# A change to a kernel

A Trainium2 kernel in raw Bass. Each change is traced through the code before it is run; then its result is given, and at the end why.

## The inputs

From the reference program:

~~~python
D_MODEL = 1024
BATCH = 1
SEQ = 512
DEPTH = 1
GRID_W = 64
CTX_LEN = 256
N_MOD = 6
DIFF_HEADS = 4
DIFF_DH = 64
DIFF_VD = 2 * DIFF_DH
ATTN_WIDTH = DIFF_HEADS * DIFF_VD
HY_WIDTH = D_MODEL - ATTN_WIDTH
HY_ORDER = 2
HY_DIRS = 2
HY_EMB_DIM = 33
HY_BANDS = (HY_EMB_DIM - 1) // 2
HY_FILTER_ORDER = 64
HY_DECAY_TARGET = 1e-2
HY_FAST_DECAY_PCT = 0.3
HY_SLOW_DECAY_PCT = 1.5
Q_COLS = DIFF_HEADS * 2 * DIFF_DH
K_COLS = Q_COLS
V_COLS = ATTN_WIDTH
HY_COLS = (HY_ORDER + 1) * HY_WIDTH
IN_COLS = Q_COLS + K_COLS + V_COLS + HY_COLS
MIX_WIDTH = ATTN_WIDTH + HY_WIDTH
D_FF = 2816
SHORT_CONV = 3
ROPE_BASE = 10000.0
QBLOCK = 128
EPS = 1e-6
F32 = jnp.float32
MEM_LEN = 256
MIX_WIDTH_2 = D_MODEL
HGRN_WIDTH = MIX_WIDTH_2 // 2
MLSTM_WIDTH = MIX_WIDTH_2 - HGRN_WIDTH
HGRN_HEADS = 4
HGRN_HEAD_DIM = HGRN_WIDTH // HGRN_HEADS
MLSTM_HEADS = 4
MLSTM_HEAD_DIM = MLSTM_WIDTH // MLSTM_HEADS
CONV_WIDTH = 5
XATTN_HEADS = 4
XATTN_HEAD_DIM = D_MODEL // XATTN_HEADS
CHUNK = 64
def setup_inputs(seed=0):
    out = dict(first_inputs(seed))
    for name, value in second_inputs(seed + 1).items():
        if name != "x":
            out[name + "_2"] = value
    return out
def setup_inputs(seed=0):
    import zlib
    import numpy as np
    out = dict(_drawn_inputs(seed))
    spreads = {}
    factors = {'norm_mix': 8.0,
     'norm_ffn': 8.0,
     'lam_q1': 8.0,
     'lam_k1': 8.0,
     'lam_q2': 3.715,
     'lam_k2': 24.747,
     'subln': 8.0,
     'hy_conv_b': 8.0,
     'hy_freq': 8.0,
     'hy_norm': 8.0,
     'ffn_conv_b': 8.0,
     'norm_xattn_2': 8.0,
     'norm_mem_2': 7.825,
     'hgrn_norm_2': 2.779,
     'mlstm_conv_b_2': 8.0,
     'mlstm_norm_2': 3.15,
     'norm_mlp_2': 6.518}
    for name, (base, spread) in spreads.items():
        noise = np.random.default_rng([zlib.crc32(name.encode()), seed]).standard_normal(out[name].shape)
        drawn = base * np.exp(spread * noise) if base else spread * noise
        out[name] = __import__('jax').numpy.asarray(drawn.astype(out[name].dtype))
    for name, factor in factors.items():
        out[name] = (out[name] * factor).astype(out[name].dtype)
    return out
~~~

## The kernel

This version passes the check below. Parts that the changes do not touch are left out, as marked.

~~~python
import math
from contextlib import ExitStack
import concourse.bass as bass
from concourse import mybir
import numpy as np
F32 = mybir.dt.float32
I32 = mybir.dt.int32
ALU = mybir.AluOpType
ACT = mybir.ActivationFunctionType
AX = mybir.AxisListType.X
P = 128
D = 1024
L = 512
CTX = 256
MEM = 256
KD = D // P
NT = L // P
HEADS = 4
DH = 64
KEYS = CTX + L
FFT = KEYS // P
HW = 512
HC = HW // P
# ... lines 24 to 40 left out
          ("mlstm_norm_2", 4)]
PCOL = {}
NPAR = 0
for _n, _w in PARAMS:
    PCOL[_n] = (NPAR, NPAR + _w)
    NPAR += _w
CONSTS = [("ident", 128), ("swap", 128), ("neg_t", 4)]
CCOL = {}
NCON = 0
for _n, _w in CONSTS:
# ... lines 51 to 58 stand in the diff
SPECTRA = [(o, c, m) for o in range(2) for c in ("re", "im") for m in range(2)]
def job_plan():
# ... lines 61 to 79 stand in the diff
            j += [f"hy_{HY_STEPS[n]}"]
        if n in STEP_MOD:
# ... lines 82 to 91 stand in the diff
            j += [f"Zre_{o}_{m}", f"Zim_{o}_{m}"]
        j += [f"y_{o}_{m}" for m in range(HC)]
    j += ["norm_hy"]
    j += [f"out_{m}" for m in range(KD)]
    j += ["norm_ffn"]
    for half in range(2):
        a = 2 * FFH[0] * half
        j += [f"up_{n}" for n in range(a, a + 2 * FFH[half])]
        j += [f"down_{n}" for n in range(KD * half, KD * half + KD)]
    j += ["norm_mid", "norm_mix2", "gates"]
# ... lines 102 to 104 left out
    for n, kind in enumerate(slabs2):
# ... lines 106 to 158 left out
def slab_plan():
    s = [(f"mod", n, f"mod_{n}") for n in range(4)]
    s += [("k", 0, "kc_3"), ("q", 0, "q_3"), ("v", 0, f"v_{V_ORDER[-1]}")]
    s += [("hy", n, f"hy_{4 * n + 3}") for n in range(3)]
# ... lines 163 to 179 left out
def split_plan(slab_list):
    return {k: i for i, k in enumerate([(k, n) for k, n, _ in slab_list
                                        if k in SPLIT_KINDS or (k == "in2" and n < IN2_SPLIT) or (k, n) == ("hy", 0)])}
def operand_plan():
    rest = [(n, k) for n in ("hx1", "hc", "mix", "ffn", "hx", "mix2", "mem", "xa", "ao", "mlp") for k in range(KD)]
    return {k: i for i, k in enumerate(rest)}
def norm_plan():
    n = [("norm_x", KD), ("norm_ctx", KD)]
    n += [(f"norm_o_{h}", 1) for h in range(HEADS)]
# ... lines 189 to 212 left out
def two_blocks(nc, io, out_dram):
# ... lines 214 to 220 left out
    with ExitStack() as ctx:
# ... lines 222 to 224 left out
        def sem(name):
            if name not in sems:
                sems[name] = ctx.enter_context(nc.semaphore(name))
            return sems[name]
# ... lines 229 to 253 left out
        def tiles(a, n):
            return arena[:, a:a + n, :]
        def parts(name, a, n):
            return nc.alloc_sbuf_tensor_at(name, [P, n, 512], R32, offset=arena_at + 4 * 512 * a)[:]
        def tile(a):
            return arena[:, a, :]
        def words(a, n):
            k = -(-n // 512)
            return arena[:, a:a + k, :].rearrange("p a b -> p (a b)")[:, 0:n]
        def pc(name, i=0, n=1):
            a = PCOL[name][0] + i
            return par[:, a:a + n]
        def cc(name):
# ... lines 267 to 277 stand in the diff
        Psum_f = [tiles(34, 4), tiles(42, 4)]
        Diff_f = [tiles(38, 4), tiles(52, 4)]
        raw = tiles(34, 4)
        rot_a, rot_b = [tile(38), tile(39)], [tile(42), tile(43)]
        mod_ring = [tile(a) for a in (40, 41, 44, 45)]
        mod_acc = mod_row = [tile(24), tile(33)]
        w4 = words(46, 2048)
        kall = words(46, HEADS * KEYS).rearrange("p (m t) -> p m t", m=HEADS)
        qT = tiles(52, 4)
        hc = words(52, KD * CTX).rearrange("p (k t) -> p k t", k=KD)
        delta = words(56, 2048)
        vall = tiles(56, 6)
        posT, w123 = tile(60), tile(61)
        xin = tiles(0, 8)
        zt = tiles(56, 4)
        mix = tiles(62, 8)
        hx1 = tiles(70, 8)
        Y = tiles(70, 8)
# ... lines 296 to 298 left out
        hb = tile(77)
        sq = [tile(78), tile(79)]
        hyt = [[tile(80), tile(81)], [tile(82), tile(12)]]
        cos, sin = tile(82), tile(83)
        wT = [tiles(66, 3), tiles(80, 3)]
        abuf = [words(8 + 3 * i, 2 * KEYS).rearrange("p (m t) -> p m t", m=2) for i in range(2)]
        obuf = tile(14)
        lam_in = words(80, 4 * DH).rearrange("p (a d) -> p a d", a=4)
        lam_prod = words(81, 2 * DH).rearrange("p (a d) -> p a d", a=2)
# ... lines 308 to 314 stand in the diff
        mix_lo, mix_hi = parts("mix_lo", 62, 8), parts("mix_hi", 46, 8)
        xn, xn_lo, xn_hi = tiles(48, 8), parts("xn_lo", 48, 8), parts("xn_hi", 58, 8)
        xq_in, xq_lo, xq_hi = tiles(58, 8), parts("xq_lo", 58, 8), parts("xq_hi", 48, 8)
        ff_lo, ff_hi = parts("ff_lo", 16, FFH[0]), parts("ff_hi", 32, FFH[0])
        ffa = [tile(28 + n) for n in range(4)]
        hx = tiles(0, 8)
        hx_hi = parts("hx_hi", 62, 8)
        hx_lo = []
        for a, k in ((40, 4), (78, 2), (82, 2)):
# ... lines 324 to 326 left out
        q2, kf, kb, Fc, Gc = (words(a, 2048) for a in (8, 12, 16, 20, 24))
        lff, lfb = words(28, 2048), words(32, 2048)
        AB = [(words(28 + 4 * i, 1024), words(30 + 4 * i, 1024)) for i in range(2)]
        S = [words(36 + 5 * i, 2560) for i in range(2)]
        masks_f = words(54, len(LEVELS) * P).rearrange("p (n t) -> p n t", t=P)
        zbuf, ebuf = [tile(36), tile(37)], [tile(38), tile(39)]
        Vh = tiles(46, 4)
        mix2 = tiles(50, 8)
        mq, mk, Vm = tiles(58, 4), tiles(62, 4), tiles(66, 4)
        wgate = words(44, 1024).rearrange("p (k c) -> p k c", k=KD)
# ... lines 337 to 345 left out
        S2 = [tiles(32, 4), tiles(36, 4)]
        tri = words(40, 2 * P).rearrange("p (d t) -> p d t", d=2)
        mix2_lo, mix2_hi = parts("mix2_lo", 50, 8), parts("mix2_hi", 42, 8)
        memT, hm, kmem = (words(a, KD * MEM).rearrange("p (k t) -> p k t", k=KD) for a in (16, 20, 28))
        hm_lo, hm_hi = (parts(n, a, 4).rearrange("p a c -> p (a c)").rearrange("p (k t) -> p k t", k=KD)
                        for n, a in (("hm_lo", 20), ("hm_hi", 24)))
        vmem = words(32, 2 * D).rearrange("p (t e) -> p t e", t=2)
        qx = tiles(36, 8)
        pT = tiles(44, 2)
# ... lines 355 to 371 left out
        def evicted(eng, name):
            eng.wait_ge(psum_free[jobs[name] % 8], jobs[name] // 8 + 1)
# ... lines 374 to 387 left out
        norm_acc = {"norm_x": 50, "norm_ctx": 51, "norm_hy": 60, "norm_ffn": 80, "norm_mid": 80, "norm_mem": 83, "norm_xa": 83, "norm_mlp": 83, "norm_fin": 83}
# ... lines 389 to 404 left out
        def _(sp):
# ... lines 406 to 432 left out
            load(Kdft, tables["dft_k"].rearrange("(t p) f -> p t f", p=P), "dft_k")
            load(lam_in, io["lam"].partition_broadcast(P).rearrange("p (a d) -> p a d", a=4), "lam")
            load(ctxT, io["ctxT"].rearrange("(k p) t -> p k t", p=P), "ctx")
            load(tiles(82, 2), io["rope"].rearrange("(a p) t -> p a t", p=P), "rope")
# ... lines 437 to 439 left out
            for n in range(3):
                slab("hy", n, io["w_in"], 1536 + 512 * n)
            sp.wait_ge(sem("hx1_whole"), KD)
# ... lines 443 to 445 left out
            done(sp, f"wt_{HEADS - 1}_{NT - 1}_1")
# ... lines 447 to 502 left out
        def _(pe):
            mm = nc.tensor.matmul
# ... lines 505 to 510 left out
            def begin(name):
                assert jobs[name] == nxt[0], (name, jobs[name], nxt[0])
                return open_bank(name)
            def end(ins):
                ins.then_inc(psum_full, 1)
                nxt[0] += 1
            def landed(kind, n):
                s = slabs[kind, n][0]
                pe.wait_ge(w_landed[s % 2], 32 * (s // 2 + 1))
                return W[:, s % 2, :].rearrange("p (k c) -> p k c", k=KD)
            def norm_sum(name, width=L):
                first, n = norms[name]
                ps = begin(name)
                if name in norm_acc:
                    pe.wait_ge(sq_added, sq_count[first + n - 2])
                    mm(ps[:, 0:width], ones[:], tile(norm_acc[name])[:, 0:width], start=True, stop=False)
                    pe.wait_ge(sq_ready, first + n)
                    end(mm(ps[:, 0:width], ones[:], sq[(first + n - 1) % 2][:, 0:width], start=False, stop=True))
                    return
                for k in range(n):
                    pe.wait_ge(sq_ready, first + k + 1)
                    ins = mm(ps[:, 0:width], ones[:], sq[(first + k) % 2][:, 0:width], start=k == 0, stop=k == n - 1)
                    if k < n - 1:
                        ins.then_inc(sq_used, 1)
                end(ins)
            def product(name, w, m, rhs, width=L, kk=KD):
                ps = begin(name)
                for k in range(kk):
                    ins = mm(ps[:, 0:width], w[:, k, P * m:P * m + P], rhs[:, k, 0:width], start=k == 0, stop=k == kk - 1)
                end(ins)
            def split_slab(kind, n):
                pe.wait_ge(w_lo, 2 * split_no[kind, n] + 2)
                s, _, end_ = slab_halves(kind, n)[1]
                k = end_ // 256 if kind == "down" else KD
                return [w[:, 0:end_].rearrange("p (k c) -> p k c", k=k) for w in (high(kind, n), W_lo[:, s, :])]
            def mm3(ps, lh, ll, rh, rl, start, stop):
                mm(ps, lh, rh, start=start, stop=False)
                mm(ps, lh, rl, start=False, stop=False)
                return mm(ps, ll, rh, start=False, stop=stop)
# ... lines 550 to 558 left out
            def split_product(name, w, m, op, x2, width=L, order=range(KD)):
                ps = begin(name)
                c = slice(P * m, P * m + P)
                for n, k in enumerate(order):
                    operand(op, k)
                    ins = mm3(ps[:, 0:width], w[0][:, k, c], w[1][:, k, c], x2[0][:, k, 0:width], x2[1][:, k, 0:width],
                              n == 0, n == KD - 1)
                end(ins)
            def together(banks, wh, wl, x2, ready_hi, ready_lo, done_one, middle=None, at=KD, width=L):
                for k in range(KD):
# ... lines 569 to 571 left out
                    for m, ps in enumerate(banks):
                        mm(ps[:, 0:width], wh(k, m), x2[0][:, k, 0:width], start=k == 0, stop=False)
                        mm(ps[:, 0:width], wl(k, m), x2[0][:, k, 0:width], start=False, stop=False)
                for m, ps in enumerate(banks):
                    for k in range(KD):
                        ready_lo(k)
                        ins = mm(ps[:, 0:width], wh(k, m), x2[1][:, k, 0:width], start=False, stop=k == KD - 1)
                    done_one(ins)
            def first_products(kind, op, x2, width=L, middle=None, at=KD):
                w = split_slab(kind, 0)
                hi, lo = (lambda k, m, w_=w_: w_[:, k, P * m:P * m + P] for w_ in w)
                together([open_bank(f"{kind}_{m}") for m in range(4)], hi, lo, x2,
                         lambda k: pe.wait_ge(x_hi, operand_no[op, k] + 1), lambda k: operand(op, k), end, middle, at, width)
            def modulation(s):
                if s == 0:
                    pe.wait_ge(sem("silu_ready"), 1)
                w = landed("mod", s)
                ps = begin(f"mod_{s}")
                for k in range(KD):
                    ins = mm(ps[0:2, :], silu[:, k, :], w[:, k, :], start=k == 0, stop=k == KD - 1)
                end(ins)
            def modulation_columns(s):
                ps = begin(f"modc_{s}")
                if s in SUMMED_MODS:
                    pe.wait_ge(sem("mod_summed"), s - SUMMED_MODS[0] + 1)
                    for m in range(4):
                        ins = mm(ps[:, 2 * m:2 * m + 1], mod_acc[s % 2][:, P * m:P * m + P], ones[:, 0:1], start=True, stop=True)
# ... lines 599 to 604 left out
                end(ins)
# ... lines 606 to 608 left out
            ps = begin("h1")
            end(mm(ps[0:64, :], w123[0:33, 0:64], posT[0:33, :].rearrange("p (i e) -> p e i", e=2), start=True, stop=True))
            for n in (1, 2):
                pe.wait_ge(sem("sin_done"), n)
                ps = begin(f"h{n + 1}")
                end(mm(ps[0:64, :], w123[0:64, 64 * n:64 * n + 64], hT[n - 1][0:64, :], start=True, stop=True))
                modulation(n - 1)
            pe.wait_ge(sem("sin_done"), 3)
            loaded(pe, "w4")
            for o in range(2):
                for t in range(NT):
                    for d in range(2):
                        ps = begin(f"h4_{o}_{t}_{d}")
                        end(mm(ps[:], hT[2][0:64, P * t:P * t + P], w4[0:64, 512 * (2 * o + d):512 * (2 * o + d) + 512],
                               start=True, stop=True))
# ... lines 624 to 630 stand in the diff
                src = (Psum_f if c == "re" else Diff_f)[o]
                f0 = (256 if c == "im" else 0) + P * m
                for parity in range(2):
                    ps = begin(f"K{'EO'[parity]}{c}_{o}_{m}")
# ... lines 635 to 642 stand in the diff
            for m in range(HEADS):
                split_product(f"kc_{m}", w, m, "hc", (hc_hi, hc_lo), CTX)
            def rotate(c):
                for m in range(HEADS):
                    evicted(pe, f"{c}_{m}")
                    ps = begin(f"{c}rot_{m}")
                    end(mm(ps[:], cc("swap"), raw[:, m, :], start=True, stop=True))
            w = split_slab("q", 0)
            for m in range(HEADS):
                split_product(f"q_{m}", w, m, "hx1", (hx1_hi, hx1_lo))
# ... lines 653 to 655 left out
                    modulation_columns(4 + m // 2)
            w = split_slab("v", 0)
            for n, t in enumerate(V_ORDER):
                if n == 2:
                    rotate("q")
                ps = begin(f"v_{t}")
                op, hi, lo, a = ("hc", hc_hi, hc_lo, P * t) if t < 2 else ("hx1", hx1_hi, hx1_lo, P * (t - 2))
                for k in range(KD):
                    operand(op, k)
# ... lines 665 to 673 stand in the diff
                for n in range(2):
                    ps = begin(f"wt_{h}_{t}_{n}")
                    for c in range(3):
# ... lines 677 to 682 stand in the diff
            for n in range(HEADS * NT + 3):
                if n < HEADS * NT:
                    h, t = divmod(n, NT)
                    for m in (1, 0):
                        for e in range(2):
# ... lines 688 to 719 stand in the diff
                    pe.wait_ge(sem("fold_done"), 2 * (HC * o + c + 1))
                    for t, ps in enumerate(banks):
                        d, h = divmod(t, 2)
                        ins = nc.tensor.transpose(ps[:, P * c:P * c + P], folded[:, c, d, P * h:P * h + P], ident)
                        if c == HC - 1:
                            end(ins)
                loaded(pe, "dft_z")
                for m in range(HC):
                    for d, c in enumerate(("Zre", "Zim")):
                        for t in range(2):
                            evicted(pe, f"zt_{o}_{2 * d + t}")
                        ps = begin(f"{c}_{o}_{m}")
                        f0 = 512 * d + P * m
                        for t in range(2):
                            ins = mm(ps[:], Zdft[:, t, f0:f0 + P], zt[:, 2 * d + t, :], start=t == 0, stop=t == 1)
                        end(ins)
                loaded(pe, "idft")
                for c in range(HC):
                    ps = begin(f"y_{o}_{c}")
                    for d in range(2):
                        for m in range(HC):
# ... lines 741 to 745 left out
                            ins = mm(ps[:, 256 * d:256 * d + 256], Y[:, f, P * c:P * c + P], Bdft[:, f, :], start=m == 0, stop=m == HC - 1)
                    end(ins)
# ... lines 748 to 750 left out
            first_products("out", "mix", (mix_hi, mix_lo), middle=lambda: norm_sum("norm_hy"), at=4)
            w = split_slab("out", 1)
            for m in range(4):
                split_product(f"out_{4 + m}", w, m, "mix", (mix_hi, mix_lo))
            norm_sum("norm_ffn")
# ... lines 756 to 776 left out
            def second_half_product(kind, n, kk, hi, lo, ready):
                w = split_slab(kind, n)
                for c in range(2):
                    ps = begin(f"{kind}_{2 * n + c}")
# ... lines 781 to 785 left out
                    end(ins)
# ... lines 787 to 797 left out
            norm_sum("norm_mid")
            norm_sum("norm_mix2")
            pe.wait_ge(sem("ld_wgate"), 64)
            w = split_slab("in2", 0)
            gates, *banks = [open_bank(name) for name in ["gates"] + [f"hq_{m}" for m in range(HC)]]
            cols = [slice(P * m, P * m + P) for m in range(HC)]
            for k in range(KD):
                pe.wait_ge(x_hi, operand_no["hx", k] + 1)
                ins = mm(gates[:], wgate[:, k, :], hx[:, k, :], start=k == 0, stop=k == KD - 1)
                if k == KD - 1:
                    end(ins)
                for c, ps in zip(cols, banks):
                    mm(ps[:], w[0][:, k, c], hx_hi[:, k, :], start=k == 0, stop=False)
                    mm(ps[:], w[1][:, k, c], hx_hi[:, k, :], start=False, stop=False)
            for c, ps in zip(cols, banks):
                for k in range(KD):
                    operand("hx", k)
                    ins = mm(ps[:], w[0][:, k, c], hx_lo[k], start=False, stop=k == KD - 1)
                end(ins)
            for n, kind in enumerate(["ff", "fb"]):
                w = split_slab("in2", 1 + n)
                for m, c in enumerate(cols):
                    ps = begin(f"{kind}_{m}")
                    for k in range(KD):
                        ins = mm3(ps[:], w[0][:, k, c], w[1][:, k, c], hx_hi[:, k, :], hx_lo[k], k == 0, k == KD - 1)
                    end(ins)
            steps = hgrn_steps()
            def level(hp, lev):
# ... lines 826 to 829 left out
                for e in range(2):
# ... lines 831 to 835 left out
                    if lev == 512:
                        for g in range(2):
                            ps = begin(f"lv_{h}_512_{g}")
                            for c in range(2):
                                j = 2 * g + c
                                ins = mm(ps[:, 256 * c:256 * c + 256], a[:, P * j:P * j + P],
                                         b[:, 256 * (1 - g):256 * (1 - g) + 256], start=True, stop=True)
                            end(ins)
                        continue
                    ps = begin(f"lv_{h}_{lev}")
                    for j in range(NT):
                        o = j ^ 1 if lev == 256 else j
                        ins = mm(ps[:, P * j:P * j + P], a[:, P * j:P * j + P], b[:, P * o:P * o + P], start=True, stop=True)
                    end(ins)
            groups = [[(hp, lev)] for hp in range(2) for lev in [0] + LEVELS]
            groups = groups[:8] + [[(0, 256), (0, 512)]] + groups[8:] + [[(1, 256), (1, 512)]]
            for n, kind in enumerate(["hi", "hg", "mq", "mk", "mv", "mo"]):
                w = landed("in2", 3 + n)
                last = kind == "mo"
                for m in range(HC):
                    if kind in ("hi", "mv"):
                        ps = begin(f"{kind}_{m}")
                        for k in range(KD):
                            ins = mm(ps[:], hx[:, k, P * m:P * m + P], w[:, k, :], start=k == 0, stop=k == KD - 1)
                        end(ins)
                    elif not (last and m >= 2):
                        product(f"{kind}_{m}", w, m, hx)
# ... lines 863 to 866 left out
                if n % 3 == 2:
                    hp = n // 3
                    for e in range(2):
# ... lines 870 to 876 left out
                        ps = begin(f"ho_{h}")
                        for j in range(NT):
                            ins = mm(ps[:], Vh[:, j, P * h:P * h + P], S[e][:, 512 * j:512 * j + 512], start=j == 0, stop=j == NT - 1)
                        end(ins)
                    for e in range(2):
                        if last:
                            product(f"{kind}_{2 + e}", w, 2 + e, hx)
                        norm_sum(f"norm_ho_{2 * hp + e}")
            pe.wait_ge(sem("gate_a"), 2)
            ps = begin("acol")
            for t in range(NT):
                ins = nc.tensor.transpose(ps[:, 64 * t:64 * t + 64], m_a[0:64, P * t:P * t + P], ident[0:64, 0:64])
            end(ins)
# ... lines 890 to 893 left out
            for h in range(HEADS):
                sels = [ident[0:64, 32 * d + h:32 * d + h + 1].to_broadcast([64, P]) for d in range(2)]
                for d, c in enumerate("fb"):
                    ps = begin(f"br_{h}_{c}")
                    end(mm(ps[:], sels[d], m_R[0:64, :], start=True, stop=True))
                for t in range(NT):
                    ps = begin(f"g_{h}_{t}")
                    end(mm(ps[:], mk[:, h, P * t:P * t + P], mq[:, h, :], start=True, stop=True))
                if h:
                    norm_sum(f"norm_mo_{h - 1}")
                for d, c in enumerate("fb"):
                    order = range(NT) if d == 0 else range(NT - 1, -1, -1)
                    for kind in ("num", "den"):
                        ps = begin(f"{kind}_{h}_{c}")
                        for n, j in enumerate(order):
# ... lines 909 to 914 left out
                            ins = mm(ps[:, lo:hi], lhs, S2[d][:, j, lo:hi], start=n == 0, stop=n == NT - 1)
                        end(ins)
                    ps = begin(f"bg_{h}_{c}")
                    end(mm(ps[:], sels[d], m_g[0:64, :], start=True, stop=True))
            first_products("out2", "mix2", (mix2_hi, mix2_lo), middle=lambda: norm_sum(f"norm_mo_{HEADS - 1}"), at=KD - 1)
            norm_sum("norm_mem", MEM)
            w = split_slab("out2", 1)
            for m in range(4):
                split_product(f"out2_{4 + m}", w, m, "mix2", (mix2_hi, mix2_lo))
            first_products("xk", "mem", (hm_hi, hm_lo), MEM)
            w = split_slab("xk", 1)
            for m in range(4):
                split_product(f"xk_{4 + m}", w, m, "mem", (hm_hi, hm_lo), MEM)
            norm_sum("norm_xa")
            for n in range(2):
                w = split_slab("xv", n)
                for t in range(2):
                    ps = begin(f"xv_{n}_{t}")
# ... lines 933 to 935 left out
                    end(ins)
            first_products("xq", "xa", (xq_hi, xq_lo))
            w_xq = split_slab("xq", 1)
# ... lines 939 to 943 left out
            def probs_T(h, t):
                pe.wait_ge(sem("p_ready"), NT * h + t + 1)
                ps = begin(f"xt_{h}_{t}")
                for n in range(2):
                    ins = nc.tensor.transpose(ps[:, P * n:P * n + P], pbuf[t % 2][:, P * n:P * n + P], ident)
                end(ins)
            out3_banks = []
            def out3_high(tiles_):
                w = split_slab("xo", 0)
                if not out3_banks:
                    out3_banks.extend(open_bank(f"out3_{m}") for m in range(4))
                for k in tiles_:
                    pe.wait_ge(x_hi, operand_no["ao", k] + 1)
                    for m, ps in enumerate(out3_banks):
                        for part in w:
                            mm(ps[:], part[:, k, P * m:P * m + P], ao_hi[:, k, :], start=k == 0 and part is w[0], stop=False)
            for n in range(XH * NT + 2):
# ... lines 961 to 963 left out
                if n < XH * NT:
# ... lines 965 to 968 left out
                    ps = begin(f"xs_{h}_{t}")
                    for k in range(2):
                        ins = mm(ps[:, 0:MEM], qx[:, 2 * h + k, P * t:P * t + P], kmem[:, 2 * h + k, :], start=k == 0, stop=k == 1)
                    end(ins)
# ... lines 973 to 975 left out
                if n in XQ_STEPS:
                    m = XQ_STEPS.index(n)
                    split_product(f"xq_{4 + m}", w_xq, m, "xa", (xq_hi, xq_lo))
                if n >= 2:
                    if t == NT - 1:
                        for t in range(NT):
                            evicted(pe, f"xt_{h}_{t}")
                        for e in range(2):
                            ps = begin(f"xo_{h}_{e}")
                            for n_ in range(2):
                                c0 = XD * h + P * e
                                ins = mm(ps[:], vmem[:, n_, c0:c0 + P], pT[:, n_, :], start=n_ == 0, stop=n_ == 1)
                            end(ins)
            out3_high(range(2 * (XH - 1), KD))
            w = split_slab("xo", 0)
            for m, ps in enumerate(out3_banks):
                for k in range(KD):
                    operand("ao", k)
                    ins = mm(ps[:], w[0][:, k, P * m:P * m + P], ao_lo[:, k, :], start=False, stop=k == KD - 1)
                end(ins)
            w = split_slab("xo", 1)
            for m in range(4):
                split_product(f"out3_{4 + m}", w, m, "ao", (ao_hi, ao_lo))
            norm_sum("norm_mlp")
# ... lines 1000 to 1024 left out
            norm_sum("norm_fin")
            assert nxt[0] == NJ
        @block.scalar
        def _(act):
# ... lines 1029 to 1078 left out
            def mod_rows_out(s):
                if s in (2, 3, 8, 9):
                    done(act, f"modc_{s - 2}")
                copy(mod_row[s % 2][0:2, :], f"mod_{s}", PS[jobs[f"mod_{s}"] % 8][0:2, :])
            log_exp_tables()
            mod_rows_out(0)
# ... lines 1085 to 1087 left out
                for i in range(8 * o, 8 * o + 8):
                    t, d = i // 2 % 4, i % 2
                    if i >= 2:
                        evicted(act, f"h4_{(i - 2) // 8}_{(i - 2) // 2 % 4}_{d}")
                    A(dec[i % 2], delta[:, 512 * (2 * o + d):512 * (2 * o + d) + 512], ACT.Exp,
                      scale=neg_taps[:, t:t + 1]).then_inc(sem("dec_ready"), 1)
            def spectrum_out(o, c, m):
                dst = (Kre if c == "re" else Kim)[o]
                copy(dst[:, m, :], f"KE{c}_{o}_{m}", PS[jobs[f"KE{c}_{o}_{m}"] % 8][:])
            mod_rows_out(1)
# ... lines 1098 to 1111 stand in the diff
                spectrum_out(*pair)
            split_w("k", 0)
            for n, (o, c, m) in enumerate(SPECTRA[5:]):
                spectrum_out(o, c, m)
                for k in range(2 * n, 2 * n + 2):
                    act.wait_ge(normed, norms["norm_x"][0] + k + 1)
                    split_x(hx1_hi[:, k, :], hx1[:, k, :], mod[:, k, 0:1])
            for k in range(6, KD):
                act.wait_ge(normed, norms["norm_x"][0] + k + 1)
                split_x(hx1_hi[:, k, :], hx1[:, k, :], mod[:, k, 0:1])
            norm_factor("norm_ctx", CTX)
# ... lines 1123 to 1131 left out
                    free(A(raw[:, m, :], ps[:], ACT.Copy), f"{c}_{m}")
            heads_out("k", 0)
            for m in range(HEADS):
                copy(kall[:, m, 0:CTX], f"kc_{m}", PS[jobs[f"kc_{m}"] % 8][:, 0:CTX])
            split_w("v", 0)
            heads_out("q", 1)
            split_w("hy", 0)
            for t in V_ORDER:
                copy(vall[:, t, :], f"v_{t}", PS[jobs[f"v_{t}"] % 8][:])
            act.wait_ge(sem("rope_done"), 2 * HEADS)
# ... lines 1142 to 1148 stand in the diff
                    if h:
                        done(act, f"o_{h - 1}")
                    copy(wT[n][:, :, P * t:P * t + P], f"wt_{h}_{t}_{n}",
                         PS[jobs[f"wt_{h}_{t}_{n}"] % 8][:, 0:384].rearrange("p (j t) -> p j t", j=3))
            def attention_exp(n):
                h, t = divmod(n, NT)
                act.wait_ge(sem("smax"), n + 1)
                if n >= 2:
                    act.wait_ge(sem("w_ready"), n - 1)
                st = stat[:, n % 2, :]
                for m in (1, 0):
                    if m == 0 and n >= 2:
                        done(act, f"wt_{(n - 2) // NT}_{(n - 2) % NT}_1")
# ... lines 1162 to 1164 left out
                        A(abuf[n % 2][:, m, 384 * e:384 * e + 384], ps[:, 0:384], ACT.Exp, bias=st[:, 6 + m:7 + m],
                          scale=DH ** -0.5, accum_out=st[:, 8 + 2 * m + e:9 + 2 * m + e]).then_inc(
                              psum_free[jobs[name] % 8], 1)
            for n in range(HEADS * NT + 3):
                if n < HEADS * NT:
                    attention_exp(n)
                if 2 <= n < HEADS * NT + 2:
                    weights_out(*divmod(n - 2, NT))
                if n in HY_STEPS:
# ... lines 1174 to 1184 stand in the diff
                for t in range(NT):
                    if o:
                        done(act, "Zim_0_3")
                    copy(zt[:, t, :], f"zt_{o}_{t}", PS[jobs[f"zt_{o}_{t}"] % 8][:])
                if o == 0:
                    for h in range(HEADS):
                        act.wait_ge(normed, sum(norms[f"norm_o_{h}"]))
                        split_x(mix_hi[:, h, :], mix[:, h, :])
            done(act, "Zim_1_3")
# ... lines 1194 to 1508 left out
        def _(dve):
# ... lines 1510 to 1555 left out
            def spectrum_pair(o, c, m):
                name = f"KO{c}_{o}_{m}"
                k = (Kre if c == "re" else Kim)[o]
                evicted(dve, f"KE{c}_{o}_{m}")
                ps = full(dve, name)
                if c == "re":
                    V.tensor_tensor(k[:, 2 + m, :], k[:, m, :], ps[:], ALU.subtract)
                else:
                    V.tensor_tensor(k[:, 2 + m, :], ps[:], k[:, m, :], ALU.subtract)
                free(V.tensor_tensor(k[:, m, :], k[:, m, :], ps[:], ALU.add), name)
            def mod_column(s):
                ps = full(dve, f"modc_{s}")
                n = 2 if s < 4 else 1
                b = pc("b_mod", 4 * s, 4).unsqueeze(2).to_broadcast([P, 4, n])
                free(V.tensor_tensor(mod[:, 4 * s:4 * s + 4, 0:n], ps[:, 0:8].rearrange("p (m c) -> p m c", c=2)[:, :, 0:n], b, ALU.add), f"modc_{s}")
# ... lines 1571 to 1589 left out
            for o in range(2):
# ... lines 1591 to 1601 left out
                    evicted(dve, b_)
                    if t == 0:
                        link(V.memset(hb[0:1, :], 0.0))
                    link(V.tensor_tensor(pd, pf, hb, ALU.subtract))
                    V.tensor_tensor(pf, pf, hb, ALU.add).then_inc(sem("filter_ready"), 1)
                    dve.wait_ge(sem("filter_ready"), NT * o + t + 1)
                mod_column(o)
            loaded(dve, "lam")
            link(V.tensor_tensor(lam_prod, lam_in[:, 0:4:2, :], lam_in[:, 1:4:2, :], ALU.mult))
# ... lines 1611 to 1623 stand in the diff
                spectrum_pair(*pair)
            split_w("k", 0)
            for k in range(KD):
                split_x("hx1", k, hx1_lo[:, k, :], hx1[:, k, :], hx1_hi[:, k, :], mod[:, k, 0:1])
            normalise("norm_ctx", lambda k: ctxT[:, k, :], lambda k: gain_c[:, k:k + 1], lambda k: hc[:, k, :], CTX)
            for k in range(KD):
                split_x("hc", k, hc_lo[:, k, :], hc[:, k, :], hc_hi[:, k, :], mod[:, k, 1:2])
            dve.wait_ge(sem("lam_exp"), 1)
            link(V.tensor_tensor(lam[:, 3:4], lam[:, 1:2], lam[:, 0:1], ALU.subtract))
            link(V.tensor_scalar(lam[:, 2:3], lam[:, 3:4], -LAM_INIT, None, ALU.add))
# ... lines 1634 to 1649 left out
            rope("k", lambda m: kall[:, m, CTX:KEYS], 0)
            mod_products(5, range(KD))
            split_w("v", 0)
            mod_column(4)
            mod_products(6, range(KD))
            dve.wait_ge(sem("rope_done"), HEADS)
            done(dve, "v_1")
            mod_column(5)
            rope("q", lambda m: qT[:, m, :], HEADS)
            split_w("hy", 0)
            mod_products(7, range(KD))
            mod_column(6)
            def hyena_taps(m):
                dve.wait_ge(sem("hy_mid"), m + 1)
                ps = full(dve, f"hy_{m}")
# ... lines 1665 to 1671 stand in the diff
                n = NT * h + t
                st = stat[:, n % 2, :]
                for m in range(2):
                    for e in range(2):
                        evicted(dve, f"s_{h}_{t}_{m}_{e}")
                link(V.tensor_tensor(st[:, 12:14], st[:, 8:12:2], st[:, 9:12:2], ALU.add))
                link(V.reciprocal(st[:, 12:14], st[:, 12:14]))
                link(V.tensor_tensor(st[:, 14:15], st[:, 13:14], lam[:, 2:3], ALU.mult))
                w = abuf[n % 2][:, 0, :]
# ... lines 1681 to 1694 left out
            def head_norm(h):
                normalise(f"norm_o_{h}", lambda k: obuf, lambda k: subln[:], lambda k: mix[:, h, :])
            def head_split(h):
                split_x("mix", h, mix_lo[:, h, :], mix[:, h, :], mix_hi[:, h, :])
            score_max(0)
            for n in range(HEADS * NT):
                if n + 1 < HEADS * NT:
                    score_max(n + 1)
                if n in HY_STEPS:
                    hyena_taps(HY_STEPS[n])
# ... lines 1705 to 1714 stand in the diff
            for o, c, m in SPECTRA:
                evicted(dve, f"KO{c}_{o}_{m}")
            def fold(o, c):
                z = u[:, c, :]
                if o:
                    for t in range(NT):
                        done(dve, f"zt_0_{t}")
                V.tensor_tensor(folded[:, c, 0, :], z[:, 0:256], z[:, 511:255:-1], ALU.add).then_inc(sem("fold_done"), 1)
                V.tensor_tensor(folded[:, c, 1, :], z[:, 0:256], z[:, 511:255:-1], ALU.subtract).then_inc(sem("fold_done"), 1)
            dve.wait_ge(normed, sum(norms[f"norm_o_{HEADS - 1}"]))
# ... lines 1725 to 2140 left out
        def _(pool):
# ... lines 2142 to 2155 left out
            add_squares("norm_x")
            add_squares("norm_ctx", CTX)
# ... lines 2158 to 2165 left out
            for k in range(KD):
                G.tensor_tensor(hx1[:, k, :], hx1_lo[:, k, :].bitcast(F32), hx1_hi[:, k, :].bitcast(F32), ALU.add).then_inc(sem("hx1_whole"), 1)
# ... lines 2168 to 2199 left out
            load(tiles(82, 2), io["bias_rows"].partition_broadcast(P).rearrange("p (a t) -> p a t", a=2), "bias_rows")
# ... lines 2201 to 2275 left out
def kernel(**inputs):
# ... lines 2277 to 2299 left out
    arrays = {
        "params": par, "xT": a["x"][0].T, "ctxT": a["ctx"][0].T, "memT": a["mem_2"][0].T,
# ... lines 2302 to 2315 left out
~~~

## The check

Each version is built for the chip and then run in the instruction-level simulator with its race detector on. The run must end, and the outputs must be finite and agree with the reference within bounds. A version can fail by a data race, a semaphore race, a deadlock, NaN or inf, wrong values, a read of memory that it has not written, or a refusal by the build. The simulator fills memory that was never written with NaN and refuses most reads of bytes that still belong to an earlier tile.

## Change 1, to the kernel above

~~~diff
--- before.py
+++ after.py
@@ -51,8 +51,10 @@
     CCOL[_n] = (NCON, NCON + _w)
     NCON += _w
 V_ORDER = list(range(FFT))
-HY_STEPS = {2: 4, 3: 5, 4: 6, 6: 7, 7: 8, 8: 9, 10: 10, 11: 11}
-STEP_MOD = {12: 8, 14: 9, 15: 10, 16: 11}
+HY_STEPS = {0: 2, 1: 3, 3: 4, 4: 5, 5: 6, 7: 7, 8: 8, 9: 9, 11: 10, 12: 11}
+STEP_MOD = {13: 8, 15: 9, 16: 10, 17: 11}
+O_STEPS = {6: 0, 10: 1, 14: 2, 17: 3}
+NORM_O_STEPS = {7: 0, 11: 1, 15: 2, 18: 3}
 SUMMED_MODS = (4, 5, 6, 7)
 XQ_STEPS = [3, 5, 8, 10]
 XO_SPLIT_0, XO_SPLIT_1 = 6, 15
@@ -61,19 +63,21 @@
     j = []
     j += ["h1", "h2", "mod_0", "h3", "mod_1"]
     j += [f"h4_0_{t}_{d}" for t in range(NT) for d in range(2)] + ["modc_0", "mod_2"]
-    j += [f"h4_1_{t}_{d}" for t in range(NT) for d in range(2)] + ["modc_1", "mod_3", "modc_2", "norm_x"]
+    j += [f"h4_1_{t}_{d}" for t in range(NT) for d in range(2)] + ["modc_1", "mod_3", "modc_2"]
     for n, (o, c, m) in enumerate(SPECTRA):
         j += [f"KE{c}_{o}_{m}", f"KO{c}_{o}_{m}"]
-        if n == 0:
-            j += ["modc_3"]
+        if n == 1:
+            j += ["modc_3", "norm_x"]
     j += ["norm_ctx"]
     j += [f"k_{m}" for m in range(HEADS)] + [f"kc_{m}" for m in range(HEADS)]
     j += ["q_0"] + [f"krot_{m}" for m in range(HEADS)] + ["q_1", "modc_4", "q_2", "q_3", "modc_5"]
     j += [f"v_{t}" for t in V_ORDER[:2]] + [f"qrot_{m}" for m in range(HEADS)] + [f"v_{t}" for t in V_ORDER[2:]]
-    j += ["modc_6"] + [f"hy_{m}" for m in range(HC)] + ["modc_7"]
+    j += ["modc_6", "hy_0", "hy_1", "modc_7"]
     for n in range(HEADS * NT + 3):
         if n < HEADS * NT:
             j += [f"s_{n // NT}_{n % NT}_{m}_{e}" for m in (1, 0) for e in range(2)]
+        if n in O_STEPS and n < HEADS * NT:
+            j += [f"o_{O_STEPS[n]}"]
         if 2 <= n < HEADS * NT + 2:
             j += [f"wt_{(n - 2) // NT}_{(n - 2) % NT}_{e}" for e in range(2)]
         if n in HY_STEPS:
@@ -82,10 +86,10 @@
             j += [f"mod_{STEP_MOD[n]}"]
         if n - 1 in STEP_MOD:
             j += [f"modc_{STEP_MOD[n - 1]}"]
-        if n >= 2 and (n - 2) % NT == NT - 1:
-            j += [f"o_{(n - 2) // NT}"]
-        if n >= 3 and (n - 3) % NT == NT - 1:
-            j += [f"norm_o_{(n - 3) // NT}"]
+        if n in O_STEPS and n >= HEADS * NT:
+            j += [f"o_{O_STEPS[n]}"]
+        if n in NORM_O_STEPS:
+            j += [f"norm_o_{NORM_O_STEPS[n]}"]
     for o in range(2):
         j += [f"zt_{o}_{t}" for t in range(NT)]
         for m in range(HC):
@@ -267,11 +271,11 @@
             a, b = CCOL[name]
             return con[:, a:b]
         ident = cc("ident")
-        Kdft = tiles(12, 4)
+        Kdft = tiles(62, 4)
         Zdft = words(4, 2 * 1024).rearrange("p (t f) -> p t f", t=2)
         Bdft = words(8, 8 * 256).rearrange("p (f t) -> p f t", f=8)
         folded = words(12, 4 * 512).rearrange("p (c d t) -> p c d t", c=HC, d=2)
-        ctxT = words(8, KD * CTX).rearrange("p (k t) -> p k t", k=KD)
+        ctxT = words(66, KD * CTX).rearrange("p (k t) -> p k t", k=KD)
         Kre = [tiles(16 + 9 * o, 4) for o in range(2)]
         Kim = [tiles(20 + 9 * o, 4) for o in range(2)]
         u = tiles(34, 12)
@@ -308,7 +312,7 @@
         x = tiles(70, 8)
         W_hi = parts("weights_hi", 0, 16).rearrange("p (s a) c -> p s (a c)", s=2)
         W_hi_in = {kind: parts("weights_hi_" + kind, a, 8).rearrange("p a c -> p (a c)")
-                   for kind, a in (("k", 62), ("q", 8), ("v", 62), ("hy", 8))}
+                   for kind, a in (("k", 8), ("q", 62), ("v", 8), ("hy", 62))}
         hx1_lo, hx1_hi = parts("hx1_lo", 70, 8), parts("hx1_hi", 0, 8)
         hc_lo, hc_hi = (parts(n, a, 4).rearrange("p a c -> p (a c)").rearrange("p (k t) -> p k t", k=KD)
                         for n, a in (("hc_lo", 52), ("hc_hi", 78)))
@@ -624,7 +628,6 @@
                 modulation_columns(o)
                 modulation(2 + o)
             modulation_columns(2)
-            norm_sum("norm_x")
             loaded(pe, "dft_k")
             for n, (o, c, m) in enumerate(SPECTRA):
                 pe.wait_ge(sem("filter_ready"), NT * (o + 1))
@@ -635,8 +638,9 @@
                     for t in range(2):
                         ins = mm(ps[:], Kdft[:, 2 * parity + t, f0:f0 + P], src[:, 2 * parity + t, :], start=t == 0, stop=t == 1)
                     end(ins)
-                if n == 0:
+                if n == 1:
                     modulation_columns(3)
+                    norm_sum("norm_x")
             norm_sum("norm_ctx", CTX)
             first_products("k", "hx1", (hx1_hi, hx1_lo))
             w = split_slab("k", 0)
@@ -665,9 +669,9 @@
                     ins = mm3(ps[:], hi[:, k, a:a + P], lo[:, k, a:a + P], w[0][:, k, :], w[1][:, k, :], k == 0, k == KD - 1)
                 end(ins)
             modulation_columns(6)
-            w = split_slab("hy", 0)
-            for m in range(HC):
-                split_product(f"hy_{m}", w, m, "hx1", (hx1_hi, hx1_lo))
+            w_hy0 = split_slab("hy", 0)
+            for m in range(2):
+                split_product(f"hy_{m}", w_hy0, m, "hx1", (hx1_hi, hx1_lo))
             modulation_columns(7)
             def weights_T(h, t):
                 pe.wait_ge(sem("w_ready"), NT * h + t + 1)
@@ -677,6 +681,16 @@
                         j = 3 * n + c
                         ins = nc.tensor.transpose(ps[:, P * c:P * c + P], abuf[t % 2][:, 0, P * j:P * j + P], ident)
                     end(ins)
+            def head_output(h):
+                for t in range(NT):
+                    for e in range(2):
+                        evicted(pe, f"wt_{h}_{t}_{e}")
+                for t in range(FFT):
+                    evicted(pe, f"v_{t}")
+                ps = begin(f"o_{h}")
+                for j in range(FFT):
+                    ins = mm(ps[:], vall[:, j, P * h:P * h + P], wT[j // 3][:, j % 3, :], start=j == 0, stop=j == FFT - 1)
+                end(ins)
             pe.wait_ge(sem("rope_done"), 2 * HEADS)
             for m in range(HEADS):
                 evicted(pe, f"kc_{m}")
@@ -688,32 +702,31 @@
                             ps = begin(f"s_{h}_{t}_{m}_{e}")
                             end(mm(ps[:, 0:384], qT[64 * m:64 * m + 64, h, P * t:P * t + P],
                                    kall[64 * m:64 * m + 64, h, 384 * e:384 * e + 384], start=True, stop=True))
+                if n in O_STEPS and n < HEADS * NT:
+                    head_output(O_STEPS[n])
                 if 2 <= n < HEADS * NT + 2:
                     weights_T(*divmod(n - 2, NT))
                 if n in HY_STEPS:
                     m = HY_STEPS[n]
-                    if m == HC:
-                        pe.wait_ge(sem("hx1_whole"), KD)
-                    if m % 4 == 0:
-                        w_hy = landed("hy", m // 4)
-                    product(f"hy_{m}", w_hy, m % 4, hx1)
+                    if m < HC:
+                        split_product(f"hy_{m}", w_hy0, m, "hx1", (hx1_hi, hx1_lo))
+                    else:
+                        if m % 4 == 0:
+                            w_hy = landed("hy", m // 4)
+                        ps = begin(f"hy_{m}")
+                        for k in range(KD):
+                            if m == HC:
+                                pe.wait_ge(sem("hx1_whole"), k + 1)
+                            ins = mm(ps[:], w_hy[:, k, P * (m % 4):P * (m % 4) + P], hx1[:, k, :], start=k == 0, stop=k == KD - 1)
+                        end(ins)
                 if n in STEP_MOD:
                     modulation(STEP_MOD[n])
                 if n - 1 in STEP_MOD:
                     modulation_columns(STEP_MOD[n - 1])
-                if n >= 2 and (n - 2) % NT == NT - 1:
-                    h = (n - 2) // NT
-                    for t in range(NT):
-                        for e in range(2):
-                            evicted(pe, f"wt_{h}_{t}_{e}")
-                    for t in range(FFT):
-                        evicted(pe, f"v_{t}")
-                    ps = begin(f"o_{h}")
-                    for j in range(FFT):
-                        ins = mm(ps[:], vall[:, j, P * h:P * h + P], wT[j // 3][:, j % 3, :], start=j == 0, stop=j == FFT - 1)
-                    end(ins)
-                if n >= 3 and (n - 3) % NT == NT - 1:
-                    norm_sum(f"norm_o_{(n - 3) // NT}")
+                if n in O_STEPS and n >= HEADS * NT:
+                    head_output(O_STEPS[n])
+                if n in NORM_O_STEPS:
+                    norm_sum(f"norm_o_{NORM_O_STEPS[n]}")
             for o in range(2):
                 banks = [open_bank(f"zt_{o}_{t}") for t in range(NT)]
                 for c in range(HC):
@@ -1098,14 +1111,14 @@
             decays(0)
             mod_rows_out(2)
             decays(1)
-            mod_rows_out(3)
             loaded(act, "x")
             norm_squares("norm_x", lambda k: xin[:, k, :])
+            mod_rows_out(3)
             act.wait_ge(sem("lam_sum"), 1)
             A(lam[:, 0:2], lam[:, 0:2], ACT.Exp).then_inc(sem("lam_exp"), 1)
-            spectrum_out(*SPECTRA[0])
+            for pair in SPECTRA[:2]:
+                spectrum_out(*pair)
             norm_factor("norm_x")
-            spectrum_out(*SPECTRA[1])
             loaded(act, "ctx")
             norm_squares("norm_ctx", lambda k: ctxT[:, k, :], CTX)
             for pair in SPECTRA[2:5]:
@@ -1142,7 +1155,7 @@
             def hyena_mid(m):
                 ps = full(act, f"hy_{m}")
                 A(u[:, m, :], ps[:], ACT.Identity, scale=pc("hy_conv_w", 12 + m), bias=pc("hy_conv_b", m)).then_inc(sem("hy_mid"), 1)
-            for m in range(HC):
+            for m in range(2):
                 hyena_mid(m)
             def weights_out(h, t):
                 for n in range(2):
@@ -1174,11 +1187,13 @@
                     hyena_mid(HY_STEPS[n])
                 if n in STEP_MOD:
                     mod_rows_out(STEP_MOD[n])
-                if n >= 3 and (n - 3) % NT == NT - 1:
-                    h = (n - 3) // NT
+                if n in O_STEPS:
+                    h = O_STEPS[n]
                     if h:
                         act.wait_ge(normed, norms[f"norm_o_{h - 1}"][0] + 1)
                     copy(obuf, f"o_{h}", PS[jobs[f"o_{h}"] % 8][:])
+                if n in NORM_O_STEPS:
+                    h = NORM_O_STEPS[n]
                     evicted(act, f"o_{h}")
                     norm_stat(f"norm_o_{h}", lambda k: obuf, features=2 * DH)
             for o in range(2):
@@ -1611,13 +1626,14 @@
             V.tensor_reduce(lam[:, 0:2], lam_prod, AX, ALU.add).then_inc(sem("lam_sum"), 1)
             dve.wait_ge(sem("silu_ready"), 1)
             mod_column(2)
-            spectrum_pair(*SPECTRA[0])
+            for pair in SPECTRA[:2]:
+                spectrum_pair(*pair)
             mod_column(3)
             for n in range(4):
                 evicted(dve, f"modc_{n}")
             link(V.scalar_tensor_tensor(gain_x[:], mod[:, 8:16, 0], 1.0, pc("norm_mix", 0, 8), ALU.add, ALU.mult))
             link(V.scalar_tensor_tensor(gain_c[:], mod[:, 8:16, 1], 1.0, pc("norm_mix", 0, 8), ALU.add, ALU.mult))
-            for pair in SPECTRA[1:4]:
+            for pair in SPECTRA[2:4]:
                 spectrum_pair(*pair)
             normalise("norm_x", lambda k: xin[:, k, :], lambda k: gain_x[:, k:k + 1], lambda k: hx1[:, k, :])
             for pair in SPECTRA[4:]:
@@ -1665,7 +1681,7 @@
                 w = [pc("hy_conv_w", 12 * i + m) for i in (0, 2)]
                 link(V.scalar_tensor_tensor(u[:, m, 1:L], ps[:, 0:L - 1], w[0], u[:, m, 1:L], ALU.mult, ALU.add))
                 free(V.scalar_tensor_tensor(u[:, m, 0:L - 1], ps[:, 1:L], w[1], u[:, m, 0:L - 1], ALU.mult, ALU.add), f"hy_{m}")
-            for m in range(HC):
+            for m in range(2):
                 hyena_taps(m)
             mod_column(7)
             def combine(h, t):
@@ -1705,10 +1721,10 @@
                 combine(*divmod(n, NT))
                 if n - 1 in STEP_MOD:
                     mod_column(STEP_MOD[n - 1])
-                if n >= NT and n % NT == 2:
-                    head_norm(n // NT - 1)
-            mod_column(10)
-            mod_column(11)
+                if n in NORM_O_STEPS:
+                    head_norm(NORM_O_STEPS[n])
+            for s in (9, 10, 11):
+                mod_column(s)
             head_norm(HEADS - 1)
             for m in range(3 * HC):
                 evicted(dve, f"hy_{m}")
~~~

### Trace

**Step 1. Hunks.**
- `HY_STEPS`, `STEP_MOD`, `O_STEPS`, `NORM_O_STEPS`: hy_2 and hy_3 move into steps 0 and 1; the mod steps shift by one; o moves to 6, 10, 14, 17 and its norm to 7, 11, 15, 18.
- `job_plan`: norm_x moves after the second spectrum pair; bank numbers change.
- `Kdft` moves from tiles 12-15 to 62-65, `ctxT` from 8-11 to 66-69.
- `W_hi_in`: k and v at 8-15, q and hy at 62-69.
- PE: norm_x moved, `w_hy0` kept, `head_output` split out, hy_4 waits per k on `hx1_whole`.
- ACT: `mod_rows_out(3)` after the norm_x squares; two spectra before `norm_factor`; `obuf` copy separated from the norm.
- DVE: two pairs before `mod_column(3)`; head_norm at the new steps; columns 9-11 after the loop.

**Step 2. Does the job list match PE order?** `begin` asserts it. In a step the plan gives s, early o, wt, hy, mod, modc, late o, norm_o. PE issues the same sequence. The prologue gives modc_6, hy_0, hy_1, modc_7 in both. After spectrum n=1 both have modc_3 then norm_x. Step 18 gives modc_11 and norm_o_3 in both. The assertions hold.

**Step 3. Can the early part deadlock?** PE opens norm_x eight jobs after modc_1, which DVE frees in `mod_column(1)`. The third KE needs mod_3's bank, which ACT frees after the x squares. Those squares need x and Pool's sums. norm_x uses the `norm_acc` branch, so PE only consumes the last square. ACT's `mod_rows_out(3)` waits for modc_1, which precedes mod_3 on PE. ACT then needs `lam_sum`, which DVE raises before its first pair. ACT frees KE 0 and 1 before waiting for norm_x, and DVE reads KO 0 and 1 before modc_3. No cycle forms.

**Step 4. Are the square buffers safe across norm_x and norm_ctx?** `norm_factor("norm_x")` still precedes `norm_squares("norm_ctx", ...)` on ACT, so PE has finished with the last norm_x square. The ring is not overrun.

**Step 5. Who shares 62-69 and 8-15 early?** Old q sat on the region that held both `ctxT` and `Kdft`; new q does too, with the halves exchanged. Kdft's readers are the spectra, and norm_ctx follows them on PE; ACT has `norm_factor("norm_ctx", CTX)` before the omitted lines that split q. The wait for DVE's reads of `ctxT` is in lines 1123-1131, left out, so an order inside the split that depended on the halves cannot be checked. k at 8-15 now has no visible earlier tenant. Lines 296-298 define more early tiles; whether one lies in 62-69 is not printed either. Those are residual risks.

**Step 6. v and hy high parts.** v takes k's old bytes and hy takes q's, the same pairings as before. v at 8-15 overlaps `abuf` (8-13) and `obuf` (14). ACT's first `abuf` write follows full s_0_0, and PE issues s_0_0 after every v product. PE matmuls complete in program order, as the Trainium skill's TensorE page states, so v is finished.

**Step 7. hy high lives longer: does wT[0] at 66-68 overwrite it?** hy_2 reads at step 0, hy_3 at step 1. The first `wT[0]` write is ACT's copy of wt_0_0_0 at step 2, after that job is full. PE issues wt_0_0 after hy_3, so that full count covers hy_3. `mix[:, 0, :]` at tile 62 is written at DVE step 7, after norm_o_0. Both overlaps are ordered.

**Step 8. hx1 in place.** `hx1` and `hx1_lo` share 70-77, so Pool's sums must follow hy_3, now at step 1. That wait is in lines 2158-2165, left out; the slab plan's own name `hy_{4 * n + 3}` still names hy_3. hy_4 at step 3 waits `hx1_whole` for k+1 =1..8 before each slice; hy_5 onward follow all eight waits. SP loads `Zdft` over 4-7 only after `hx1_whole` reaches KD.

**Step 9. Banks at steps 0 to 3.** Jobs are hy_0, hy_1, modc_7, s0 x4, hy_2, s1 x4, hy_3, s2 x4. s1 needs hy_0, hy_1, modc_7 and s0's first job: DVE frees three before its loop, ACT the fourth. s2's third job needs hy_2, freed by DVE at n=0 before `score_max(2)`. s3's second needs hy_3, freed at n=1. hy_3 itself needs s0's second bank. Nothing waits on a later action.

**Step 10. o at step 6.** PE does s(6), o_0, wt(1,0). o_0 needs wt(0,3) evicted, done by ACT at step 5, and its bank from an s job of step 5. ACT's `weights_out(1, 0)` waits for o_0 before overwriting wT. Its exp(6) waits for wt(1,0), which needs combine(4), earlier on DVE. s7's first job needs hy_6, freed at DVE n=5; the rest need s6, freed in exp(6). At step 7 norm_o_0 needs ACT's square, which needs exp(7) and wt(1,1), available by combine(5). No cycle.

**Step 11. obuf.** ACT copies o_1 at step 10 after DVE's norm_o_0 result from n=7; o_2 at 14 follows n=11; o_3 at 17 follows n=15. Each norm step waits with `evicted` for its own copy. Closed by `act.wait_ge(normed, ...)`.

**Step 12. Tail.** wt(3,1)_0 at step 15 needs o_2's bank, copied at step 14. norm_o_2 needs modc_8, read by DVE at n=14. modc_9, 10, 11 come at 16, 17, 18 and DVE reads them after its loop in that order. mod_10 overwrites `mod_row[0]` only after full mod_10, issued after modc_8; mod_11 likewise follows modc_9. o_3 at 17 follows wt(3,3). `folded` at 12-15 waits for norm_o_3, which covers the last `abuf` and `obuf` readers.

**Step 13. Weighing.** No printed line leads to a failure. The riskiest new access is hy_3 reading tiles 62-69 beside ACT's `wT[0]`; the copy's wait on full wt_0_0_0 closes it. What remains is unseen: tenants of 62-69 before the Kdft and ctxT loads, the q split's wait, and Pool's wait for hy_3. If one fails, a data race is the likely form. The forecast is a pass.

Verdict before the run: it passes the check (chance of passing: 80 in 100).

### Result

The version passed the check. It also gave the right result on a Trainium2 chip.

## Why change 1 passed

A near version deadlocked:

~~~text
DeadlockException: Deadlock detected!
simulate(): machine quiescent with 49 timeline(s) still parked — deadlock:
  core 0 I-11744: parked on SemWait { wait: SyncWait { sync_type: semaphore, id: 198, ant_name: Some("spec"), wait_mode: sem_ge_imm, wait_value: Some(2), wait_reg: None }, receive_overhead_ns: 35 }
  core 0 I-127: parked on SemWait { wait: SyncWait { sync_type: semaphore, id: 100, ant_name: Some("psum_full"), wait_mode: sem_ge_imm, wait_value: Some(128), wait_reg: None }, receive_overhead_ns: 0 }
[cut]
~~~

From that version to this one:

~~~diff
--- before.py
+++ after.py
@@ -1188,9 +1188,11 @@
                 if n in STEP_MOD:
                     mod_rows_out(STEP_MOD[n])
-                if n in NORM_O_STEPS:
-                    h = NORM_O_STEPS[n]
+                if n in O_STEPS:
+                    h = O_STEPS[n]
                     if h:
                         act.wait_ge(normed, norms[f"norm_o_{h - 1}"][0] + 1)
                     copy(obuf, f"o_{h}", PS[jobs[f"o_{h}"] % 8][:])
+                if n in NORM_O_STEPS:
+                    h = NORM_O_STEPS[n]
                     evicted(act, f"o_{h}")
                     norm_stat(f"norm_o_{h}", lambda k: obuf, features=2 * DH)
~~~

Before the change `o_h` already came one step ahead of its norm, and it still does. Issuing `o_0` to `o_2` one step later, now before that step's `wt` jobs, could most easily have closed a cycle over PSUM banks. In this version, by the printed plan, `o_0` is job 118 (counting from 0) and `wt_1_1_1` is job 126, so both use bank 6. PE can open `wt_1_1_1` only after ACT has copied `o_0` out. At n=7 ACT's `attention_exp(7)` waits for `wt_1_1_1` before its m=0 half, and `weights_out(1, 1)` needs it too. The copy under `if n in O_STEPS:` runs at n=6, before both, so the bank is free.

The near version copied only under `if n in NORM_O_STEPS:`, at n=7, after those waits: ACT waits for PE and PE for ACT. PE then stops before job 126. The message's parked wait, `psum_full` at 128, is for job 127, `hy_7`, which comes after it. It is likely SP's wait on slab reuse, a victim of the cycle. The message names neither partner of the cycle, and the `spec` wait is likely downstream too.

The deciding rule comes from the code: a bank reopens eight jobs later only after its eviction, so no engine may wait for the later job before doing that eviction.

The trace in hindsight. The deciding step is 10, but it closes the risk only in part. It checks `o_0`'s own bank and the s jobs of step 7, then calls wt(1,1) available without asking whose bank `wt_1_1_1` takes: `o_0`'s, 126 - 118 = 8. Step 12 does make that kind of check for `o_2` (job 176) and wt(3,1)_0 (job 184). Step 13 ranks the tile 62-69 overlap as the riskiest place, not this one. Steps 5 and 8 rest on left-out lines: early tenants of 62-69, the q split's wait and Pool's wait for `hy_3`. The pass shows no race there in the simulator, and the chip run gave the right result.

To carry over. When a PSUM eviction is moved relative to other waits on the same engine, find the job eight places later in the bank order and check that the evicting engine does not wait for that job first.
